# A change to a kernel

A Trainium2 kernel in raw Bass. Each change is traced through the code before it is run; then its result is given, and at the end why.

## The inputs

From the reference program:

~~~python
D_MODEL = 1024
BATCH = 1
SEQ = 512
DEPTH = 1
N_META = 16
GRID_W = 64
Q_BLOCK = 128
HEAD_DIM = 64
ROPE_THETA = 10000.0
EPS = 1e-6
A_HEADS = 8
A_KV_HEADS = 2
A_GROUP = A_HEADS // A_KV_HEADS
A_WIDTH = A_HEADS * HEAD_DIM
A_KV_WIDTH = A_KV_HEADS * HEAD_DIM
B_HEADS = 4
B_VDIM = 2 * HEAD_DIM
B_WIDTH = B_HEADS * B_VDIM
MIX_WIDTH = A_WIDTH + B_WIDTH
IN_WIDTH = A_WIDTH + 2 * A_KV_WIDTH + 3 * B_WIDTH
D_FF = -(-8 * D_MODEL // (3 * 256)) * 256
MLA_HEADS = 8
MLA_Q_RANK = 384
MLA_KV_RANK = 256
MLA_NOPE_DIM = 64
MLA_ROPE_DIM = 32
MLA_V_DIM = 64
MLA_QK_DIM = MLA_NOPE_DIM + MLA_ROPE_DIM
FOX_HEADS = 8
FOX_HEAD_DIM = 64
FOX_WIDTH = FOX_HEADS * FOX_HEAD_DIM
MIX_WIDTH_2 = MLA_HEADS * MLA_V_DIM + FOX_WIDTH
BLOCK_Q = 128
IN_SPLITS = (MLA_Q_RANK, MLA_KV_RANK, MLA_ROPE_DIM, FOX_WIDTH, FOX_WIDTH, FOX_WIDTH, FOX_HEADS)
IN_WIDTH_2 = sum(IN_SPLITS)
PEER_HEADS = 8
N_KEYS = 128
N_EXPERTS = N_KEYS * N_KEYS
PEER_QDIM = 256
PEER_HALF = PEER_QDIM // 2
def setup_inputs(seed=0):
    out = dict(first_inputs(seed))
    for name, value in second_inputs(seed + 1).items():
        if name != "x":
            out[name + "_2"] = value
    return out
def setup_inputs(seed=0):
    import zlib
    import numpy as np
    out = dict(_drawn_inputs(seed))
    spreads = {}
    factors = {'a_q_norm_g': 8.0,
     'a_k_norm_g': 8.0,
     'b_lambda_k1': 8.0,
     'b_lambda_q2': 8.0,
     'b_ada_2': 7.54,
     'norm1_g_2': 8.0,
     'mla_qa_g_2': 8.0,
     'mla_kva_g_2': 8.0,
     'w_uq_2': 2.899,
     'mla_q_g_2': 8.0,
     'mla_k_g_2': 8.0,
     'fox_q_g_2': 8.0,
     'fox_k_g_2': 8.0,
     'norm2_g_2': 8.0}
    for name, (base, spread) in spreads.items():
        noise = np.random.default_rng([zlib.crc32(name.encode()), seed]).standard_normal(out[name].shape)
        drawn = base * np.exp(spread * noise) if base else spread * noise
        out[name] = __import__('jax').numpy.asarray(drawn.astype(out[name].dtype))
    for name, factor in factors.items():
        out[name] = (out[name] * factor).astype(out[name].dtype)
    return out
~~~

## The kernel

This version passes the check below. Parts that the changes do not touch are left out, as marked.

~~~python
from contextlib import ExitStack
import numpy as np
import concourse.bass as bass
from concourse import mybir
ALU = mybir.AluOpType
ACT = mybir.ActivationFunctionType
F32 = mybir.dt.float32
F32R = mybir.dt.float32r
I32 = mybir.dt.int32
U32 = mybir.dt.uint32
AX = mybir.AxisListType
P = 128
D = 1024
KD = D // P
# ... lines 15 to 21 left out
HD = 64
SCALE = HD ** -0.5
LAM_INIT = 0.2
MLA_QK = 96
MLA_SCALE = MLA_QK ** -0.5
QR, KVR = 384, 256
LAT = 680
HEADS2 = 16
PH, TOPK, NKEYS = 8, 16, 128
SLOTS = PH * TOPK
DT = T - 1
DN = DT * P
# ... lines 34 to 41 stand in the diff
UR, VR, GB, RW = 3, 3, 4, 3
NCAND = 16 + 15 * 8
FIRST_ROW, LAST_ROW = 4, NE - AHEAD
LOW = -3.0e38
MASK = -(2.0 ** 100)
CH = 2048
# ... lines 48 to 55 left out
WR = 6
C_G1, C_GF, C_N1, C_N2, C_BADA, C_QA, C_KVA, NCOL = 0, 8, 16, 24, 32, 80, 83, 85
K_ID, K_TRIU, K_MASK, K_ONES, K_IOTA, K_FREQ, NCONST = 0, 128, 256, 384, 512, 528, 544
RA_ROPE, RA_SUB, RA_LAM, NRA = 0, 512, 640, 896
# ... lines 60 to 66 left out
def build(nc, wst, wada, x_in, meta_in, cols_in, rowsa_in, rowsb_in, rope_in, const_in, pos_in,
          subk_in, peer_u, peer_v, out):
    ctx = ExitStack()
    with ctx:
        def sb(name, shape, dt=F32):
            return ctx.enter_context(nc.sbuf_tensor(name, shape, dt))
        def sem(name):
            return ctx.enter_context(nc.semaphore(name))
        def cut(arena, at, *dims):
            n = int(np.prod(dims))
            v = arena[:, at:at + n]
            if len(dims) == 2:
                return v.rearrange("p (a b) -> p a b", a=dims[0])
            if len(dims) == 3:
                return v.rearrange("p (a b c) -> p a b c", a=dims[0], b=dims[1])
            return v
# ... lines 83 to 86 left out
        ps = ctx.enter_context(nc.psum_tensor("ps", [P, 8, 512], F32))
        x = sb("x", [P, T, D])
        big_at = -(-nc.sbuf_base // 32) * 32
        big = sb("big", [P, WR * CH + 4224])
        r2 = sb("r2", [P, 17312])
        r2_at = big_at + 4 * (WR * CH + 4224)
# ... lines 93 to 97 left out
        rowsa = sb("rowsa", [P, NRA - 512])
# ... lines 99 to 106 left out
        ident = const[:, K_ID:K_ID + P]
# ... lines 108 to 112 left out
        ring = cut(big, 0, WR, CH)
        hT = cut(big, WR * CH, KD, KEYS)
# ... lines 115 to 145 left out
        def halves(name, byte, n):
            return nc.alloc_sbuf_tensor_at(name, [P, n], F32R, offset=byte)
        w_hi_f = halves("w_hi", r2_at + 4 * 8192, 2 * CH)
        w_lo_f = halves("w_lo", big_at, WR * CH)
        h_hi_f = halves("h_hi", big_at + 4 * WR * CH, KD * KEYS)
        h_lo_f = halves("h_lo", r2_at + 4 * 13216, KD * 512)
        mid_f = halves("mid", r2_at + 4 * 4096, 2 * CH)
        mid_hi, mid_lo = cut(mid_f, 0, 2, CH), cut(mid_f, 0, KD, 512)
        a_hi_f = halves("a_hi", big_at + 4 * WR * CH, 2 * D)
        a_lo_f = halves("a_lo", big_at + 4 * (WR * CH + 2 * D), 2 * D)
        a_hi, a_lo = cut(a_hi_f, 0, 2, 2, 512), cut(a_lo_f, 0, 2, 2, 512)
        h2_lo_f = halves("h2_lo", r2_at, KD * 512)
        w2_hi_f = halves("w2_hi", big_at + 4 * (WR * CH + 4224 + 17312), 2 * CH)
        h2_lo, w2_hi = cut(h2_lo_f, 0, KD, 512), cut(w2_hi_f, 0, 2, CH)
        o2_hi = cut(h2_lo_f, 0, 2, CH)
        h2_full = cut(r2, 0, KD, 512)
        w_hi, w_lo = cut(w_hi_f, 0, 2, CH), cut(w_lo_f, 0, WR, CH)
# ... lines 163 to 171 left out
        qktok = [[cut(r2, at, 8, MLA_QK), cut(r2, at + 768, 8, MLA_QK)] for at in (12960, 14496)]
# ... lines 173 to 177 left out
        latn = cut(big, WR * CH, 640)
        latT = cut(big, WR * CH + 640, 2, 5 * P)
        msq = cut(big, WR * CH + 1920, 2, 8, MLA_QK)
        rp = cut(big, WR * CH + 3456, 4, 8, 16)
        pair_r = cut(halves("pair_r", big_at + 4 * (WR * CH + 3968), 2 * P), 0, 2, P)
        prob2 = cut(big, WR * CH, 4, 512)
        probT2 = cut(big, WR * CH + 2048, 2, 512)
# ... lines 185 to 198 left out
        keys = cut(r1, 10720, NKEYS)
        r1_at = big_at + 4 * (WR * CH + 4224 + 17312)
        hd_hi = cut(halves("hd_hi", r1_at + 4 * 4096, KD * DN), 0, KD, DN)
        hd_lo = cut(halves("hd_lo", r1_at + 4 * (4096 + KD * DN), KD * DN), 0, KD, DN)
        uraw = cut(r2, 9216, UR, D)
        uT_hi = cut(halves("uT_hi", r2_at + 4 * (9216 + UR * D), D), 0, 2, KD // 2, P)
        uT_lo = cut(halves("uT_lo", r2_at + 4 * (10240 + UR * D), D), 0, 2, KD // 2, P)
        x_flat = x.rearrange("p t d -> p (t d)")
        act_ring = ([x_flat[:, DN * s:DN * s + DN] for s in range(INX)]
                    + [r2[:, DN * (AHEAD - 1 - s):DN * (AHEAD - s)] for s in range(INX, AHEAD)])
# ... lines 209 to 212 left out
        topi = cut(r2, 14912, T, 2 * SLOTS).bitcast(U32)
        besti = cut(r2, 15936, T, SLOTS).bitcast(U32)
        gate = cut(r2, 16448, T, SLOTS)
        gst = cut(r2, 16960, 2, T * PH)
        stage = [cut(big, NKEYS * HT * b, NKEYS, HT) for b in range(2)]
        one = [[cut(r1, CHUNK * P * (2 * b + a), CHUNK, P) for a in range(2)] for b in range(4)]
        slotT = [gates[:, 0, 0:384], gates[:, 0, 384:768], r1[:, 10240:10624]]
        xback = [cut(big, 8192 + D * i, D) for i in range(T)]
        hot = cut(r2, 0, 2, SLOTS, TOPK)
        rank_bits = cut(r2, 14368, 2, SLOTS).bitcast(U32)
        ranks = cut(r2, 14624, 2, SLOTS)
        wrap = cut(big, NKEYS * P, SLOTS)
        topf = cut(r1, 11104, 2, SLOTS)
        picks = [v.rearrange("p (a s) -> p a s", a=2) for v in (gates[:, 0, 768:1024], r1[:, 10848:11104], rowsb[:, 0:256])]
        gring = cut(big, 0, 2, 2 * DT, GB * HT)
        w_of = cut(big, 4096, 2, DN)
        ew_lo = cut(halves("ew_lo", big_at + 4 * 4096, 2 * DN), 0, 2, DN)
        ew_hi = cut(halves("ew_hi", big_at + 4 * (4096 + 2 * DN), 2 * DN), 0, 2, DN)
        v_hi = cut(halves("v_hi", big_at + 4 * 5632, 2 * D), 0, 2, D)
        vraw = cut(r1, 0, VR, D)
        v_lo = cut(halves("v_lo", r1_at, VR * D), 0, VR, D)
# ... lines 234 to 239 stand in the diff
        topf3 = cut(r1, 3392, 2, TOPK)
        wrap3 = cut(r1, 3424, TOPK)
        e3 = cut(r1, 3440, 2, TOPK)
        expf = cut(r1, 3472, TOPK)
        idx = cut(r1, 3488, SLOTS).bitcast(U32)
        dots = cut(r1, 3616, SLOTS)
        wts = cut(r1, 3744, SLOTS)
        u_by_key, v_by_key = (w.rearrange("(a b) d -> a b d", b=NKEYS) for w in (peer_u, peer_v))
        xd = nc.dram_tensor("xd", (T, P, D), F32).ap()
        gd = nc.dram_tensor("gd", (2 * DT, P, NKEYS * HT), F32).ap()
        x_in_s = [sem(f"x_in{t}") for t in range(5)]
        const_in_s, rope_in_s, rowsb_in_s = sem("const_in_s"), sem("rope_in_s"), sem("rowsb_in_s")
# ... lines 252 to 258 stand in the diff
        s_ready, max_ready, exp_done, comb_done, pt_ready, pta_done, ptb_done, av_ready, o_done = (
            sem(n) for n in ("s_ready", "max_ready", "exp_done", "comb_done", "pt_ready", "pta_done",
                             "ptb_done", "av_ready", "o_done"))
        once_act, once_dve = sem("once_act"), sem("once_dve")
        LAM_EXP, C_EXP, LOG, SINES = 1, 2, 3, 4
        LAM_SUMS, LOGITS, LOG_GATES, ANGLES, GATE_SUMS = 1, 2, 3, 4, 5
# ... lines 265 to 279 left out
            sem(n) for n in ("la_rms", "la_n", "la_tr", "la_T", "la_acc", "la_ev"))
        mq_red, mq_rms, mq_tok, mq_tr, mq_ev = (sem(n) for n in ("mq_red", "mq_rms", "mq_tok", "mq_tr", "mq_ev"))
        s2_ready, max2, exp2, pt2, pt2_done, av2, o2_done = (
            sem(n) for n in ("s2_ready", "max2", "exp2", "pt2", "pt2_done", "av2", "o2_done"))
        h2_tr, h2_ev, qp_acc, qp_ev, sk_acc, sk_ev = (
# ... lines 285 to 291 stand in the diff
        v_load = [sem(f"v_load{i}") for i in range(VR)]
        keys_acc, u_tr, u_hi_done, u_lo_done, v_hi_done, v_lo_done = (
            sem(n) for n in ("keys_acc", "u_tr", "u_hi_done", "u_lo_done", "v_hi_done", "v_lo_done"))
        a_acc, a_ready, w_done, ew_hi_done, ew_lo_done, v_acc = (
            sem(n) for n in ("a_acc", "a_ready", "w_done", "ew_hi_done", "ew_lo_done", "v_acc"))
        u_in = [sem(f"u_in{i}") for i in range(RW)]
        v_in = [sem(f"v_in{i}") for i in range(RW)]
        top3, gate3, idx_ready, dots_done, gelu_done, u_row, v_row = (
# ... lines 300 to 305 stand in the diff
        def chunk(eng, c):
            eng.wait_ge(w_load[c % WR], 16 * (c // WR + 1))
        def high_of(c):
            if c < W_GU:
                return (mid_hi if c < W_OUT + 2 else w2_hi)[:, (c - W_OUT) % 2, :]
# ... lines 311 to 330 left out
        for d in range(SLOTS):
# ... lines 332 to 334 left out
        rows3 += [(1, n) for n in range(SLOTS - 24, SLOTS)]
# ... lines 336 to 344 left out
            if n >= 2:
                for q in range(4):
                    eng.wait_ge(g_out[n % 2][q], 16 * (n // 2))
        def gates_out(eng, q):
            for b in range(2):
# ... lines 350 to 355 stand in the diff
        @block.sync
        def _(sp):
            for t in range(T):
                sp.dma_start(x[:, t, :], x_in[t]).then_inc(x_in_s[t], 16)
            for c in range(WR):
                sp.dma_start(ring[:, c, :], wst[c]).then_inc(w_load[c], 16)
            whole = (NCHUNK - WR) // WR
            with sp.Fori(0, whole) as i:
                for c in range(WR):
                    sp.wait_ge(w_used, i * WR + (c + 1))
                    sp.dma_start(ring[:, c, :], wst[bass.ds(i * WR + (WR + c), 1), :, :].rearrange("a p n -> p (a n)")
                                 ).then_inc(w_load[c], 16)
            for c in range(WR * (whole + 1), NCHUNK):
                sp.wait_ge(w_used, c - WR + 1)
                sp.dma_start(ring[:, c % WR, :], wst[c]).then_inc(w_load[c % WR], 16)
            def load_u(j):
                if j >= UR:
                    sp.wait_ge(u_tr, 2 * (j - UR) + 2)
                sp.dma_start(uraw[:, j % UR, :], u_by_key[:, j, :]).then_inc(u_load[j % UR], 16)
# ... lines 375 to 386 left out
            for j in range(UR):
# ... lines 388 to 391 left out
            for j in range(UR, AHEAD):
                load_u(j)
            sp.wait_ge(g_acc, DT * NCH)
            for i in range(VR):
                load_v(i)
            load_u(AHEAD)
            for b in range(2):
                load_gates(b)
            for j in range(AHEAD + 1, AHEAD + UR):
                load_u(j)
            for i in range(NE):
                if i + AHEAD + UR < NE:
                    load_u(i + AHEAD + UR)
# ... lines 405 to 408 left out
                if i == LAST_ROW + 4:
                    sp.wait_ge(u_row, SLOTS)
                    sp.wait_ge(v_row, SLOTS)
# ... lines 412 to 415 left out
            sp.dma_start(out[DT], xback[DT]).then_inc(y_out, 16)
            for t in range(DT):
# ... lines 418 to 421 left out
        def _(pool):
            pool.memset(qz, 0.0).then_inc(setup_pool, 1)
            def split(c):
                chunk(pool, c)
                pool.tensor_copy(high_of(c), ring[:, c % WR, :]).then_inc(w_hi_done, 1)
                pool.wait_ge(w_hi_done, split_no(c))
                pool.tensor_tensor(w_lo[:, c % WR, :], ring[:, c % WR, :], high_of(c).bitcast(F32),
# ... lines 429 to 449 left out
            pool.drain().then_inc(setup_pool, 1)
# ... lines 451 to 462 left out
            for t in range(1, DT):
# ... lines 464 to 466 left out
            for kind, n in rows3:
                rows, got, done, table = ((urows, u_in, u_row, peer_u), (vrows, v_in, v_row, peer_v))[kind]
                if kind == 0 and n % TOPK == 0:
                    pool.wait_ge(idx_ready, n // TOPK + 1)
                if n >= RW:
                    pool.wait_ge(done, n - RW + 1)
# ... lines 473 to 475 left out
        def _(act):
# ... lines 477 to 481 left out
            act.dma_start(rowsa[:], rowsa_in[:, 512:NRA].broadcast_to([P, NRA - 512])).then_inc(rope_in_s, 16)
            act.dma_start(rowsb[:], rowsb_in[:, D:NRB].broadcast_to([P, NRB - D])).then_inc(rowsb_in_s, 16)
            act.dma_start(pos[:], pos_in).then_inc(rowsb_in_s, 16)
            def norm(layer, tiles, junk):
                for t in tiles:
                    o, n = ln_base[layer] + t, rows_of(t)
                    if layer == 0:
                        act.wait_ge(x_in_s[t], 16)
                        if t == 0:
                            act.wait_ge(setup_dve, 1)
# ... lines 492 to 498 left out
                    act.activation(junk[0:n, t % 2, :], src, ACT.Square, scale=1 / 32, bias=zero[0:n, :],
# ... lines 500 to 510 left out
            def pj_evac(j):
# ... lines 512 to 514 left out
                if j == 0:
                    act.wait_ge(setup_pool, 1)
                b = ps[:, j % 4, 0:256].rearrange("p (c n) -> p c n", c=2)
                if n in (0, 1, 3, 4):
                    h = 4 * n if n < 2 else 8 + 4 * (n - 3)
                    act.activation(qz[0:64, h:h + 4:2, s:s + P], b[0:64], ACT.Copy)
                    act.activation(qz[64:P, h + 1:h + 4:2, s:s + P], b[64:P], ACT.Copy).then_inc(pj_ev, 1)
                elif n == 2:
                    act.activation(kTa[:, :, s:s + r], b[:, :, 0:r], ACT.Copy).then_inc(pj_ev, 1)
                else:
                    act.activation(kTb[:, 2 * (n - 5):2 * (n - 5) + 2, s:s + r], b[:, :, 0:r],
                                   ACT.Copy).then_inc(pj_ev, 1)
# ... lines 527 to 549 left out
            def high_part(c):
# ... lines 551 to 553 left out
                act.activation(high_of(c), ring[:, c % WR, :], ACT.Copy).then_inc(w_hi_done, 1)
# ... lines 555 to 562 left out
            def prob_evac(p):
# ... lines 564 to 566 left out
                act.activation(probT[:, p % 2, 0:512], ps[:, 4 + p % 2, :], ACT.Copy).then_inc(pta_done, 1)
# ... lines 568 to 574 left out
            for t in range(T):
                act.wait_ge(sub_sq, t + 1)
                act.activation(ost[:, 1, 4 * t:4 * t + 4], ost[:, 0, 4 * t:4 * t + 4], ACT.Sqrt,
                               bias=eps[:], scale=1 / 128).then_inc(sub_rms, 1)
            def mix_and_norm(first, layer, junk):
                for t in range(T + 1):
                    if t < T:
                        act.wait_ge(mixt_tr, first + t + 1)
                        act.activation(h_hi[:, :, t * P:(t + 1) * P],
                                       ps[:, 0:2, :].rearrange("p a (b n) -> p (a b) n", n=P),
                                       ACT.Copy).then_inc(mixt_ev, 1)
# ... lines 586 to 592 left out
            def high_act(g):
                if g >= 2:
                    act.wait_ge(w_used, W_DOWN + g - 1)
                act.activation(a_hi[:, g % 2], aT[:, 2 * g:2 * g + 2, :], ACT.Copy).then_inc(a_hi_done, 1)
# ... lines 597 to 599 left out
            act.activation(ctmp, crow, ACT.Exp, scale=-1.0, bias=zero[:]).then_inc(once_act, 1)
            for f in range(NF):
# ... lines 602 to 608 left out
                for g in range(2):
                    if f == gate_at[g] + 1:
                        act.wait_ge(gate_acc, g + 1)
                        act.activation(gates[:, g, :].rearrange("p (a b) -> p a b", a=2),
                                       ps[:, 4 + 2 * g:6 + 2 * g, :], ACT.Copy).then_inc(gate_ev, 1)
# ... lines 614 to 624 left out
            def fx_evac(k):
# ... lines 626 to 629 left out
                act.activation(dst[:, h:h + 4, t * P:(t + 1) * P],
                               ps[:, k % 4, :].rearrange("p (a n) -> p a n", a=4), ACT.Copy).then_inc(fx_ev, 1)
            def latent_squares(t):
                for i, (at, n) in enumerate(((0, QR), (QR, KVR))):
                    act.drain()
                    act.activation(lat_junk[:, 0:n], lat[:, t, at:at + n], ACT.Square, scale=n ** -0.5, bias=zero[:],
# ... lines 636 to 639 left out
            for j in range(9 * T):
# ... lines 641 to 646 left out
                if n < 3:
                    first = 256 * ((n + 2) % 3)
                    w = min(256, LAT - first)
                    act.activation(lat[:, t, first:first + w], b[:, 0:w], ACT.Copy)
                elif n < 7:
# ... lines 652 to 655 left out
                    act.activation(fsq, b, ACT.Square, scale=1 / 8, bias=zero[:])
                    act.activation(fraw[:, k % 2, :], b, ACT.Copy)
                else:
                    act.activation(v_fox[:, t, 256 * (n - 7):256 * (n - 6)], b, ACT.Copy)
# ... lines 660 to 675 left out
            act.activation(pair_r[:, 0, :], ident, ACT.Copy)
            act.activation(pair_r[:, 1, :], maskt, ACT.Copy)
            def latent_evac(t):
                for g in range(4):
                    dst = qT_mla if g < 2 else kT_mla
                    act.wait_ge(mq_tr, 4 * t + g + 1)
                    act.activation(dst[0:MLA_QK, 4 * (g % 2):4 * (g % 2) + 4, t * P:(t + 1) * P],
                                   ps[0:MLA_QK, 6 + g % 2, :].rearrange("p (a n) -> p a n", a=4),
                                   ACT.Copy).then_inc(mq_ev, 1)
            for t in range(T):
# ... lines 686 to 695 left out
                act.activation(qtok, ps[:, 2:4, 0:384].rearrange("p a (b n) -> p a b n", n=MLA_QK), ACT.Copy)
                kv = ps[:, 4:6, :].rearrange("p a (b n) -> p (a b) n", n=P)
                act.activation(ktok[:, :, 0:64], kv[:, :, 0:64], ACT.Copy)
                act.activation(v_mla[:, t, :].rearrange("p (h n) -> p h n", h=8), kv[:, :, 64:P], ACT.Copy)
                act.activation(ktok[:, :, 64:96], each(lat[:, t, 640:672], 8), ACT.Copy)
# ... lines 701 to 707 left out
                act.activation(mst[:, 1, t, :], mst[:, 0, t, :], ACT.Sqrt, bias=eps[:],
                               scale=1 / MLA_QK).then_inc(mq_rms, 1)
            latent_evac(T - 1)
            for i in range(T * HEADS2 + 1):
                if i < T * HEADS2:
# ... lines 713 to 716 left out
                    act.activation(prob2[:, i % 4, 0:(t + 1) * P], ps[:, i % 2, 0:(t + 1) * P], ACT.Exp,
                                   scale=MLA_SCALE if h < 8 else SCALE, bias=sst2[:, 1, i:i + 1],
                                   accum_out=sst2[:, 2, i:i + 1])
                    act.drain().then_inc(exp2, 1)
                if i >= 1:
# ... lines 722 to 726 left out
                    act.activation(probT2[:, u % 2, 0:n], ps[:, 2 + u % 2, 0:n], ACT.Copy).then_inc(pt2_done, 1)
            mix_and_norm(T, 3, xn4)
            act.wait_ge(h2_tr, 1)
            act.activation(h2.rearrange("p (a b) -> p a b", a=2), ps[:, 4:6, :], ACT.Copy).then_inc(h2_ev, 1)
            def u_high(s):
                act.wait_ge(u_tr, s + 1)
                if s >= 2:
                    act.wait_ge(a_acc, s - 1)
                act.activation(uT_hi[:, s % 2], ps[:, in_bank(s), :].rearrange("p (k n) -> p k n", k=KD // 2), ACT.Copy
                               ).then_inc(u_hi_done, 1)
            def v_high(i):
# ... lines 738 to 740 left out
                act.activation(v_hi[:, i % 2, :], vraw[:, i % VR, :], ACT.Copy).then_inc(v_hi_done, 1)
            def w_high(i):
                act.wait_ge(w_done, i + 1)
                if i >= 2:
                    act.wait_ge(v_acc, i - 1)
                act.activation(ew_hi[:, i % 2, :], w_of[:, i % 2, :], ACT.Copy).then_inc(ew_hi_done, 1)
            def gelu(j):
# ... lines 748 to 755 stand in the diff
                    if c >= 4:
                        act.wait_ge(sk_acc, c - 3)
                    act.activation(qpT[:, c % 4, :], ps[:, c % 4, :], ACT.Copy).then_inc(qp_ev, 1)
                if c >= 1:
                    act.wait_ge(sk_acc, c)
                    act.activation(scf[:, :, (c - 1) * P:c * P],
                                   ps[:, 4 + (c - 1) % 4, :].rearrange("p (t n) -> p t n", t=T),
                                   ACT.Copy).then_inc(sk_ev, 1)
# ... lines 764 to 785 stand in the diff
                    h, at = n * CHUNK // HT, n * CHUNK % HT
                    if at == 0:
# ... lines 788 to 794 stand in the diff
                        act.wait_ge(g_ev, n + 1)
# ... lines 796 to 809 stand in the diff
                act.wait_ge(top3, h + 1)
                g = gate[:, DT, TOPK * h:TOPK * h + TOPK]
                act.activation(g, g, ACT.Exp, bias=zero[:]).then_inc(gate3, 1)
            def gelu3(h):
                act.wait_ge(dots_done, h + 1)
                d = dots[:, TOPK * h:TOPK * h + TOPK]
                act.activation(d, d, ACT.Gelu_apprx_tanh, bias=zero[:]).then_inc(gelu_done, 1)
            for i in range(NE):
                s = 2 * (i + AHEAD)
                if i + AHEAD - 1 < NE:
                    gelu(i + AHEAD - 1)
                if s + 1 < 2 * NE:
                    u_high(s + 1)
# ... lines 823 to 825 left out
                if s + 2 < 2 * NE:
                    u_high(s + 2)
# ... lines 828 to 833 left out
        def _(v):
            v.memset(zero[:], 0.0)
            v.memset(eps[:], EPS)
            v.drain().then_inc(setup_dve, 1)
            def norm(layer, tiles, buf):
# ... lines 839 to 846 left out
                def evac(t):
# ... lines 848 to 862 left out
                    at = slice(t * P, t * P + n)
                    full, high, low = (h_full if layer == 1 else h2_full)[:, :, at], h_hi[:, :, at], (h_lo if layer == 1 else h2_lo)[:, :, at]
# ... lines 865 to 933 left out
            lq = rowsa[:, RA_LAM - 512:RA_LAM - 256].rearrange("p (a d) -> p a d", a=4)
# ... lines 935 to 944 left out
            def low_part(c):
                v.wait_ge(w_hi_done, split_no(c))
                v.tensor_tensor(w_lo[:, c % WR, :], ring[:, c % WR, :], high_of(c).bitcast(F32),
                                ALU.subtract).then_inc(w_lo_done, 1)
            def mixed_low(first, t, low):
                v.wait_ge(mixt_ev, first + t + 1)
                at = slice(t * P, (t + 1) * P)
                v.tensor_tensor(low[:, :, at], ps[:, 0:2, :].rearrange("p a (b n) -> p (a b) n", n=P),
                                h_hi[:, :, at].bitcast(F32), ALU.subtract).then_inc(mixt_lo, 1)
# ... lines 954 to 976 left out
            def head_out(i):
# ... lines 978 to 984 left out
                else:
                    at = 512 + P * h
# ... lines 987 to 1006 left out
            for t in range(T):
# ... lines 1008 to 1015 left out
                v.scalar_tensor_tensor(out=o, in0=o, scalar=1.0 - LAM_INIT,
                                       in1=each(rowsa[:, 0:P], 4), op0=ALU.mult, op1=ALU.mult).then_inc(mix_ready, 1)
# ... lines 1018 to 1047 left out
            for f in range(NF):
# ... lines 1049 to 1058 left out
                for g in range(2):
                    if f == gate_at[g] - 1:
                        scale = mod[:, 24 * g + KD:24 * g + 2 * KD]
# ... lines 1062 to 1070 left out
            for t in range(T):
                for half in range(2):
                    v.wait_ge(down_acc, 2 * t + half + 1)
                    xs = x[:, t, 512 * half:512 * half + 512]
                    v.tensor_tensor(xs, xs, ps[:, 2 * t + half, :], ALU.add).then_inc(down_add, 1)
# ... lines 1076 to 1128 left out
            v.wait_ge(setup_pool, 2)
            for k in range(17):
# ... lines 1131 to 1137 left out
                if k >= 1:
# ... lines 1139 to 1154 left out
                    at = HD if isk else HD + 1
# ... lines 1156 to 1244 left out
            for t in range(DT):
# ... lines 1246 to 1292 left out
            def rank_hot(a):
                v.tensor_tensor(hot[:, a], over(ranks[:, a, :], TOPK), each(iota, SLOTS), ALU.is_equal)
                return v.drain()
            def tile_ranks(t):
                v.tensor_copy(topf.rearrange("p a s -> p (a s)"), topi[:, t, :])
                pair_ranks(besti[:, t, :], rank_bits, ranks, wrap)
# ... lines 1299 to 1319 left out
            def u_low(s):
                v.wait_ge(u_hi_done, s + 1)
                v.tensor_tensor(uT_lo[:, s % 2], ps[:, in_bank(s), :].rearrange("p (k n) -> p k n", k=KD // 2),
                                uT_hi[:, s % 2].bitcast(F32), ALU.subtract).then_inc(u_lo_done, 1)
# ... lines 1324 to 1327 left out
            def w_mul(i):
# ... lines 1329 to 1331 left out
                v.wait_ge(a_ready, i + 1)
                if i >= 2:
                    v.wait_ge(v_acc, i - 1)
                v.tensor_tensor(w_of[:, i % 2, :].rearrange("p (t n) -> p t n", t=2 * DT), gring[:, b % 2, :, HT * (i % GB):HT * (i % GB) + HT],
                                act_ring[i % AHEAD].rearrange("p (t n) -> p t n", t=2 * DT), ALU.mult).then_inc(w_done, 1)
            def w_low(i):
# ... lines 1338 to 1371 stand in the diff
                                    ALU.is_equal)
                    for k in range(CHUNK):
                        at = CHUNK * c + k
                        mk = v.tensor_scalar(one[n % 4][1][:, k, :], keys, slotT[t][:, P + at:P + at + 1],
                                             slotT[t][:, 2 * P + at:2 * P + at + 1], ALU.is_equal, ALU.mult)
                    mk.then_inc(one_ready, 1)
                    if t < DT - 1 and c == 2:
# ... lines 1379 to 1390 stand in the diff
            w_low(0)
            def picks3(h):
                for a in range(2):
                    v.tensor_copy(topf3[:, a, :], topi[:, DT, SLOTS * a + TOPK * h:SLOTS * a + TOPK * h + TOPK])
                pair_ranks(besti[:, DT, TOPK * h:TOPK * h + TOPK], bits3, ranks3, wrap3)
# ... lines 1396 to 1402 left out
                v.scalar_tensor_tensor(out=expf, in0=e3[:, 0, :], scalar=float(NKEYS), in1=e3[:, 1, :], op0=ALU.mult, op1=ALU.add)
                v.drain()
                v.tensor_copy(idx[:, TOPK * h:TOPK * h + TOPK], expf).then_inc(idx_ready, 1)
            def weights3(h):
                at = slice(TOPK * h, TOPK * h + TOPK)
                s = DT * PH + h
                v.wait_ge(gate3, h + 1)
                v.tensor_reduce(gst[:, 0, s:s + 1], gate[:, DT, at], AX.X, ALU.add)
# ... lines 1411 to 1414 left out
                v.scalar_tensor_tensor(out=wts[:, at], in0=dots[:, at], scalar=gst[:, 1, s:s + 1], in1=gate[:, DT, at],
                                       op0=ALU.mult, op1=ALU.mult)
                v.drain()
            def dot_row(n):
                v.wait_ge(u_in[n % RW], 16 * (n // RW + 1))
                v.tensor_tensor_reduce(out=urows[n % RW], in0=urows[n % RW], in1=h2, scale=1.0, scalar=0.0, op0=ALU.mult,
# ... lines 1421 to 1436 left out
            def finish3():
# ... lines 1438 to 1443 left out
                v.tensor_tensor(xback[DT], xback[DT], yacc[:, 0, :], ALU.add).then_inc(y_ready, 1)
# ... lines 1445 to 1448 left out
            for i in range(NE):
                s = 2 * (i + AHEAD)
# ... lines 1451 to 1453 left out
                if s + 1 < 2 * NE:
                    u_low(s + 1)
# ... lines 1456 to 1460 left out
                if s + 2 < 2 * NE:
                    u_low(s + 2)
                for n in todo[1:]:
                    row3(n)
                for h, part in tops_at(i):
                    if part == 0:
                        key_tops(DT, h)
                        v.drain()
                    elif part == 1:
                        pair_tops(DT, h).then_inc(top3, 1)
# ... lines 1471 to 1476 left out
            for t in range(DT):
# ... lines 1478 to 1483 left out
        def _(pe):
            pe.wait_ge(const_in_s, 32)
            def norm(layer, tiles, buf):
                for t in tiles:
# ... lines 1488 to 1497 left out
                    for k in range(KD):
                        mm = pe.transpose(ps[:, b + k // 4, P * (k % 4):P * (k % 4) + n],
                                          buf[0:n, t % 2, P * k:P * k + P], ident[0:n, 0:n])
                    mm.then_inc(ln_tr, 1)
            norm(0, range(T + 1), xn)
            def linear(c, t, bank, r=P, w=256):
                wt = ring[:, c % WR, :].rearrange("p (k n) -> p k n", k=KD)
# ... lines 1505 to 1508 left out
            def pj_transposes(j):
# ... lines 1510 to 1514 left out
                for c in range(2):
                    mm = pe.transpose(ps[:, j % 4, P * c:P * c + r], tok[0:r, j % 3, P * c:P * c + P], ident[0:r, 0:r])
# ... lines 1517 to 1540 left out
            def prob_transposes(i):
# ... lines 1542 to 1550 left out
                for k in range(T):
                    pe.transpose(ps[:, 4 + i % 2, P * k:P * k + P], pr[:, P * k:P * k + P], ident)
                mm = pe.transpose(ps[0:META, 6 + i % 2, 0:P], pr[:, 512:KEYS], ident)
# ... lines 1554 to 1610 left out
            for f in range(NF):
# ... lines 1612 to 1614 left out
                w_parts = [w.rearrange("p (k u n) -> p k u n", k=KD, u=2)
                           for w in (high_of(W_GU + f), w_lo[:, (W_GU + f) % WR, :])]
# ... lines 1617 to 1623 left out
                if f in gate_at:
                    g = gate_at.index(f)
                    pe.wait_ge(gbc_ready, g + 1)
                    for k in range(KD):
                        mm = pe.matmul(ps[:, 4 + 2 * g + k // 4, P * (k % 4):P * (k % 4) + P], gbc[:, k, :], ident,
# ... lines 1629 to 1632 left out
            for f in range(NF):
# ... lines 1634 to 1636 left out
                w_parts = [w.rearrange("p (j n) -> p j n", j=2) for w in (high_of(c), w_lo[:, c % WR, :])]
                for t in range(T):
                    for half in range(2):
                        for i, (w, a) in enumerate(passes(w_parts, (a_hi[:, g % 2], a_lo[:, g % 2]))):
                            mm = pe.matmul(ps[:, 2 * t + half, :], a[:, f % 2, t * P:(t + 1) * P],
                                           w[:, f % 2, 512 * half:512 * half + 512],
# ... lines 1643 to 1648 left out
            def fx_transposes(k):
# ... lines 1650 to 1653 left out
                for c in range(4):
                    mm = pe.transpose(ps[:, k % 4, P * c:P * c + P], buf[:, c, :], ident)
# ... lines 1656 to 1683 left out
            uq = [ring[:, (W_LAT + k // 2) % WR, 768 * (k % 2):768 * (k % 2) + 768] for k in range(3)]
            ukv = ring[:, (W_LAT + 2) % WR, :].rearrange("p (k n) -> p k n", k=2)
            pe.wait_ge(fx_ev, 16)
            pe.wait_ge(p2_ev, 9 * T)
            def latent_out(t):
                for g in range(4):
# ... lines 1690 to 1693 left out
                    for c in range(4):
                        mm = pe.transpose(ps[0:MLA_QK, 6 + g % 2, P * c:P * c + P], buf[:, 4 * (g % 2) + c, :], ident)
                    mm.then_inc(mq_tr, 1)
            for t in range(T):
                pe.wait_ge(la_n, t + 1)
                for k in range(5):
                    bank, at = (0, P * k) if k < 3 else (1, P * (k - 3))
                    mm = pe.transpose(ps[:, bank, at:at + P], latn[:, P * k:P * k + P], ident)
# ... lines 1702 to 1706 left out
                for half in range(2):
                    for k in range(3):
                        pe.matmul(ps[:, 2 + half, 0:384], lT[:, k, :], uq[k][:, 384 * half:384 * half + 384],
                                  start=(k == 0), stop=(k == 2))
                for half in range(2):
                    for k in range(2):
                        mm = pe.matmul(ps[:, 4 + half, :], lT[:, 3 + k, :], ukv[:, k, 512 * half:512 * half + 512],
# ... lines 1714 to 1721 left out
            for i in range(NU + 2):
# ... lines 1723 to 1732 left out
                if 1 <= i <= NU:
# ... lines 1734 to 1737 left out
                    for k in range(u // HEADS2 + 1):
                        mm = pe.transpose(ps[:, 2 + u % 2, P * k:P * k + P], prob2[:, u % 4, P * k:P * k + P], ident)
# ... lines 1740 to 1754 left out
            for k in range(KD):
                mm = pe.transpose(ps[:, 4 + k // 4, P * (k % 4):P * (k % 4) + P], hT[:, k, DT * P:T * P], ident)
            mm.then_inc(h2_tr, 1)
            pe.wait_ge(subk_in_s, 16)
            for c in range(17):
                if c < 16:
# ... lines 1761 to 1764 left out
                    wt = ring[:, w % WR, :].rearrange("p (k n) -> p k n", k=KD)
# ... lines 1766 to 1768 left out
                    mm.then_inc(qp_acc, 1)
# ... lines 1770 to 1781 left out
            def u_transposes(s):
                if s >= 2 * NE:
                    return
                j, half = s // 2, s % 2
                if half == 0:
                    pe.wait_ge(u_load[j % UR], 16 * (j // UR + 1))
# ... lines 1788 to 1811 stand in the diff
                for t in tiles:
                    for half in range(2):
                        for n, (vv, w) in enumerate(passes((v_hi[:, i % 2], v_lo[:, i % VR]), (ew_hi[:, i % 2], ew_lo[:, i % 2]))):
                            mm = pe.matmul(ps[:, 2 + 2 * t + half, :], w[:, P * t:P * t + P], vv[:, 512 * half:512 * half + 512],
                                           start=(i == 0 and n == 0), stop=(i == NE - 1 and n == 2))
                if tiles[-1] == DT - 1:
                    mm.then_inc(v_acc, 1)
            def slot_transposes(t):
                pe.wait_ge(picks_ready, t + 1)
                if t >= 1:
                    pe.wait_ge(slot_ready, t)
                for k, src in enumerate((picks[t][:, 0, :], picks[t][:, 1, :], gate[:, t, :])):
                    mm = pe.transpose(ps[:, 2, P * k:P * k + P], src, ident)
                mm.then_inc(slot_tr, 1)
            pe.wait_ge(qp_ev, 16)
            pe.wait_ge(sk_ev, 16)
# ... lines 1828 to 1854 stand in the diff
                    u_transposes(s + 1)
                    experts_out(i, [0])
                    hidden(s)
                    u_transposes(s + 2)
                    experts_out(i, [1, 2])
                    hidden(s + 1)
                else:
                    experts_out(i, [0, 1, 2])
def _chunks(w, np):
    k, n = w.shape
    w = np.pad(w, ((0, 0), (0, -n % 256)))
    return w.reshape(k // P, P, -1, 256).transpose(2, 1, 0, 3).reshape(-1, P, CH)
def kernel(**inputs):
# ... lines 1868 to 1873 left out
    gu = _np.stack([g["w_gate"][0], g["w_up"][0]]).reshape(2, KD, P, NF, P).transpose(3, 2, 1, 0, 4).reshape(NF, P, CH)
    down = g["w_down"][0].reshape(NF // 2, 2, P, D).transpose(0, 2, 1, 3).reshape(NF // 2, P, CH)
# ... lines 1876 to 1879 left out
    uq01 = _np.pad(_np.concatenate([uq[0], uq[1]], axis=1), ((0, 0), (0, CH - 1536)))
    uq2 = _np.pad(uq[2], ((0, 0), (0, CH - 768)))
    ukv = g["w_ukv_2"].reshape(2, P, D).transpose(1, 0, 2).reshape(P, CH)
# ... lines 1883 to 1893 left out
    rowsa = _np.concatenate([*gains, g["b_subln_g"][0], g["b_lambda_q1"][0], g["b_lambda_k1"][0], g["b_lambda_q2"][0],
# ... lines 1895 to 1917 left out
    arrays = {
        "wst": wst, "wada": wada, "x_in": g["x"].reshape(T, P, D), "meta_in": g["meta_tokens"], "cols_in": cols,
        "rowsa_in": rowsa, "rowsb_in": rowsb, "rope_in": rope, "const_in": const,
        "pos_in": g["positions_2"].reshape(T, P).T,
        "subk_in": g["sub_keys_2"].reshape(16, NKEYS, P).transpose(2, 0, 1).reshape(P, CH),
# ... lines 1923 to 1932 left out
~~~

## The check

Each version is built for the chip and then run in the instruction-level simulator with its race detector on. The run must end, and the outputs must be finite and agree with the reference within bounds. A version can fail by a data race, a semaphore race, a deadlock, NaN or inf, wrong values, a read of memory that it has not written, or a refusal by the build. The simulator fills memory that was never written with NaN and refuses most reads of bytes that still belong to an earlier tile.

## Change 1, to the kernel above

~~~diff
--- before.py
+++ after.py
@@ -34,8 +34,8 @@
 NE = NKEYS
 AHEAD = 26
 INX = 10
-FIRST = 11
-EVERY = 8
+FIRST = 9
+LAST = AHEAD - 3
 HT = P // 2
 CHUNK = 4
 NCH = P // CHUNK
@@ -234,6 +234,7 @@
         urows = [cut(big, 8192 + D * i, D) for i in range(RW)]
         vrows = [cut(big, 8192 + D * (RW + i), D) for i in range(RW)]
         yacc = cut(big, 8192 + 2 * RW * D, 2, D)
+        minus = halves("minus", big_at + 4 * (WR * CH + 4096), P)[:]
         hot3 = cut(r1, 3072, TOPK, 16)
         ranks3 = cut(r1, 3328, 2, TOPK)
         bits3 = cut(r1, 3360, 2, TOPK).bitcast(U32)
@@ -252,7 +253,7 @@
         crow_in_s, subk_in_s = sem("crow_in_s"), sem("subk_in_s")
         w_load = [sem(f"w_load{i}") for i in range(WR)]
         w_used = sem("w_used")
-        setup_pool, setup_dve, rope_ready = sem("setup_pool"), sem("setup_dve"), sem("rope_ready")
+        setup_pool, setup_dve = sem("setup_pool"), sem("setup_dve")
         ln_rms, ln_xn, ln_tr, ln_hT = sem("ln_rms"), sem("ln_xn"), sem("ln_tr"), sem("ln_hT")
         pj_acc, pj_raw, pj_red, pj_rms, pj_tok, pj_tr, pj_ev = (
             sem(n) for n in ("pj_acc", "pj_raw", "pj_red", "pj_rms", "pj_tok", "pj_tr", "pj_ev"))
@@ -285,7 +286,7 @@
             sem(n) for n in ("h2_tr", "h2_ev", "qp_acc", "qp_ev", "sk_acc", "sk_ev"))
         hd_ready, top_done, gate_exp, picks_ready, slot_tr, slot_ready = (
             sem(n) for n in ("hd_ready", "top_done", "gate_exp", "picks_ready", "slot_tr", "slot_ready"))
-        keys_equal, one_ready, g_acc, g_ev = (sem(n) for n in ("keys_equal", "one_ready", "g_acc", "g_ev"))
+        one_ready, g_acc, g_ev = (sem(n) for n in ("one_ready", "g_acc", "g_ev"))
         g_out = [[sem(f"g_out{b}{q}") for q in range(4)] for b in range(2)]
         g_in = [sem(f"g_in{i}") for i in range(2)]
         u_load = [sem(f"u_load{i}") for i in range(UR)]
@@ -300,6 +301,7 @@
             sem(n) for n in ("top3", "gate3", "idx_ready", "dots_done", "gelu_done", "u_row", "v_row"))
         y_ready, y_out, x_out, x_back = sem("y_ready"), sem("y_out"), sem("x_out"), sem("x_back")
         ranks_ready, hot_ready = sem("ranks_ready"), sem("hot_ready")
+        minus_ready, u_less = sem("minus_ready"), sem("u_less")
         pj_jobs = [(n, t) for n in range(9) for t in range(T + (n in (2, 5, 6, 7, 8)))]
         QK = sum(n < 7 for n, _ in pj_jobs)
         ln_base = [0, 5, 9, 13]
@@ -350,6 +352,12 @@
                 eng.wait_ge(g_out[b][q], 16 * DT)
         def in_bank(s):
             return 3 if s % 2 and s < 2 * AHEAD else 1
+        def acc_bank(j):
+            return 4 if j % 2 == 0 and j < AHEAD else 0
+        HALVES = 2 * (LAST - FIRST)
+        def halves_after(n):
+            done = [2 * FIRST + HALVES * m // (DT * NCH) for m in (n, n + 1)]
+            return range(done[0], done[1])
         def each_pick(a):
             return topf[:, a, :].rearrange("p (h r) -> p h r", h=PH).unsqueeze(2).broadcast_to([P, PH, TOPK, TOPK])
         block = ctx.enter_context(nc.Block())
@@ -748,8 +756,14 @@
                 act.wait_ge(a_acc, 2 * j + 2)
                 if j >= AHEAD:
                     act.wait_ge(w_done, j - AHEAD + 1)
-                act.activation(act_ring[j % AHEAD], ps[:, 0, 0:DN], ACT.Gelu_apprx_tanh,
+                act.activation(act_ring[j % AHEAD], ps[:, acc_bank(j), 0:DN], ACT.Gelu_apprx_tanh,
                                bias=zero[:]).then_inc(a_ready, 1)
+            def u_rest(s):
+                act.wait_ge(u_less, s + 1)
+                if s >= 2:
+                    act.wait_ge(a_acc, s - 1)
+                act.activation(uT_lo[:, s % 2], ps[:, in_bank(s), :].rearrange("p (k n) -> p k n", k=KD // 2), ACT.Copy
+                               ).then_inc(u_lo_done, 1)
             for c in range(17):
                 if c < 16:
                     act.wait_ge(qp_acc, c + 1)
@@ -764,22 +778,28 @@
             def slots_evac(t):
                 act.wait_ge(slot_tr, t + 1)
                 act.activation(slotT[t], ps[:, 2, 0:384], ACT.Copy).then_inc(slot_ready, 1)
-            def hidden_evac(j):
-                u_high(2 * j + 1)
-                u_high(2 * j + 2)
-                gelu(j)
+            def half_evac(s):
+                if s + 1 < 2 * AHEAD:
+                    u_rest(s + 1)
+                if s % 2 and s < 2 * AHEAD - 1:
+                    gelu(s // 2)
+                if s + 2 <= 2 * AHEAD:
+                    u_high(s + 2)
             def gate_exps(t):
                 act.wait_ge(top_done, 8 * DT - DT + t + 1)
                 act.activation(gate[:, t, :], gate[:, t, :], ACT.Exp, bias=zero[:]).then_inc(gate_exp, 1)
+            act.wait_ge(qp_acc, 16)
+            act.activation(minus, ident, ACT.Copy, scale=-1.0).then_inc(minus_ready, 1)
             act.wait_ge(x_out, 16 * T)
             u_high(0)
-            for j in range(9):
-                hidden_evac(j)
-                if j in (5, 6, 7):
-                    gate_exps(j - 5)
-            slots_evac(0)
-            for j in range(9, FIRST):
-                hidden_evac(j)
+            u_high(1)
+            u_rest(0)
+            for s in range(2 * FIRST):
+                half_evac(s)
+                if s in (11, 13, 15):
+                    gate_exps((s - 11) // 2)
+                if s == 15:
+                    slots_evac(0)
             for t in range(DT):
                 for c in range(NCH):
                     n = t * NCH + c
@@ -788,7 +808,7 @@
                         stage_free(act, h)
                     act.wait_ge(g_acc, n + 1)
                     act.activation(stage[h % 2][:, :, at:at + CHUNK].rearrange("p e t -> p t e"),
-                                   ps[:, 4 + n % 4, :].rearrange("p (t e) -> p t e", t=CHUNK), ACT.Copy).then_inc(g_ev, 1)
+                                   ps[:, 5 + n % 3, :].rearrange("p (t e) -> p t e", t=CHUNK), ACT.Copy).then_inc(g_ev, 1)
                     if t < DT - 1 and c == 16:
                         slots_evac(t + 1)
                     if at + CHUNK == HT:
@@ -796,14 +816,10 @@
                         for q in range(4):
                             act.dma_start(gd[h][:, 32 * HT * q:32 * HT * q + 32 * HT],
                                           stage[h % 2][:, 32 * q:32 * q + 32, :].rearrange("p e t -> p (e t)")).then_inc(g_out[h % 2][q], 16)
-                    if n % EVERY == EVERY - 1:
-                        hidden_evac(FIRST + n // EVERY)
-            for j in range(FIRST + DT * NCH // EVERY, AHEAD):
-                if j < AHEAD - 1:
-                    hidden_evac(j)
-                else:
-                    u_high(2 * j + 1)
-                    u_high(2 * j + 2)
+                    for s in halves_after(n):
+                        half_evac(s)
+            for s in range(2 * LAST, 2 * AHEAD):
+                half_evac(s)
             w_high(0)
             v_high(0)
             def gate_exp3(h):
@@ -1338,34 +1354,21 @@
                 v.wait_ge(ew_hi_done, i + 1)
                 v.tensor_tensor(ew_lo[:, i % 2, :], w_of[:, i % 2, :], ew_hi[:, i % 2, :].bitcast(F32),
                                 ALU.subtract).then_inc(ew_lo_done, 1)
-            def hidden_low(steps):
-                for j in steps:
-                    u_low(2 * j + 1)
-                    u_low(2 * j + 2)
             for h in range(PH):
                 v.wait_ge(sk_ev, 2 * h + 2)
                 for t in range(DT):
                     key_tops(t, h)
                     v.drain()
                     pair_tops(t, h).then_inc(top_done, 1)
-                    u = DT * h + t - 16
-                    if u == 0:
-                        u_low(0)
-                    if u >= 0:
-                        hidden_low([u])
             tile_ranks(0)
-            hidden_low([8])
             v.wait_ge(keys_acc, 1)
             v.tensor_scalar(keys, ps[:, 2, 0:NKEYS], 1.0, None, ALU.subtract)
             v.drain()
             tile_picks(0)
-            hidden_low([9])
             for t in range(DT):
                 v.wait_ge(slot_ready, t + 1)
                 for c in range(NCH):
                     n = t * NCH + c
-                    if n == 3:
-                        hidden_low([10])
                     if n >= 4:
                         v.wait_ge(g_acc, n - 3)
                     v.tensor_tensor(one[n % 4][0], each(keys, CHUNK), over(slotT[t][:, CHUNK * c:CHUNK * c + CHUNK], NKEYS),
@@ -1379,12 +1382,7 @@
                         tile_ranks(t + 1)
                     if t < DT - 1 and c == 6:
                         tile_picks(t + 1)
-                    j = FIRST + n // EVERY - 1
-                    if n > EVERY and n % EVERY == 1:
-                        u_low(2 * j + 1)
-                    if n > EVERY and n % EVERY == 2:
-                        u_low(2 * j + 2)
-            hidden_low(range(FIRST + DT * NCH // EVERY - 1, AHEAD))
+            u_low(2 * AHEAD)
             gates_out(v, 1)
             w_mul(0)
             v_low(0)
@@ -1788,24 +1786,36 @@
                 before = s - 2 if s <= 2 * AHEAD else s - 1
                 if before >= 0:
                     pe.wait_ge(u_lo_done, before + 1)
+                alone = s >= 2 * AHEAD
                 for k in range(KD // 2):
                     at = P * (KD // 2 * half + k)
-                    mm = pe.transpose(ps[:, in_bank(s), P * k:P * k + P], uraw[:, j % UR, at:at + P], ident)
+                    mm = pe.matmul(ps[:, in_bank(s), P * k:P * k + P], uraw[:, j % UR, at:at + P], ident, is_transpose=True,
+                                   start=(k == 0 or alone), stop=(k == KD // 2 - 1 or alone))
                 mm.then_inc(u_tr, 1)
-            def hidden(s):
+            def hidden(s, ks=range(KD // 2)):
                 j, half = s // 2, s % 2
-                pe.wait_ge(u_lo_done, s + 1)
-                if half == 0 and j:
-                    pe.wait_ge(a_ready, j)
-                for k in range(KD // 2):
+                if ks[0] == 0:
+                    pe.wait_ge(u_lo_done, s + 1)
+                    free = j if j >= AHEAD else j - 1
+                    if half == 0 and free > 0:
+                        pe.wait_ge(a_ready, free)
+                for k in ks:
                     for i, (w, h) in enumerate(passes((uT_hi[:, s % 2], uT_lo[:, s % 2]), (hd_hi, hd_lo))):
-                        mm = pe.matmul(ps[:, 0, 0:DN], w[:, k, :], h[:, KD // 2 * half + k, :],
+                        mm = pe.matmul(ps[:, acc_bank(j), 0:DN], w[:, k, :], h[:, KD // 2 * half + k, :],
                                        start=(half == 0 and k == 0 and i == 0), stop=(half == 1 and k == KD // 2 - 1 and i == 2))
-                mm.then_inc(a_acc, 1)
-            def experts_in(j):
-                for half in range(2):
-                    u_transposes(2 * j + half + 1)
-                    hidden(2 * j + half)
+                if ks[-1] == KD // 2 - 1:
+                    mm.then_inc(a_acc, 1)
+            def u_rest(s):
+                pe.wait_ge(u_hi_done, s + 1)
+                pe.matmul(ps[:, in_bank(s), :], minus, uT_hi[:, s % 2].rearrange("p k n -> p (k n)"),
+                          start=False, stop=True, skip_group_check=True).then_inc(u_less, 1)
+            def half_in(s):
+                hidden(s, range(KD // 4))
+                if s + 1 < 2 * AHEAD:
+                    u_rest(s + 1)
+                hidden(s, range(KD // 4, KD // 2))
+                if s + 2 <= 2 * AHEAD:
+                    u_transposes(s + 2)
             def experts_out(i, tiles):
                 pe.wait_ge(v_lo_done, i + 1)
                 pe.wait_ge(ew_lo_done, i + 1)
@@ -1828,27 +1838,30 @@
             pe.wait_ge(hd_ready, DT)
             pe.matmul(ps[:, 2, 0:NKEYS], ones, triu, start=True, stop=True).then_inc(keys_acc, 1)
             u_transposes(0)
-            for j in range(9):
-                experts_in(j)
-            slot_transposes(0)
-            for j in range(9, FIRST):
-                experts_in(j)
+            u_transposes(1)
+            pe.wait_ge(minus_ready, 1)
+            u_rest(0)
+            for s in range(2 * FIRST):
+                half_in(s)
+                if s == 15:
+                    slot_transposes(0)
             for t in range(DT):
                 for c in range(NCH):
                     n = t * NCH + c
                     pe.wait_ge(one_ready, n + 1)
-                    if n >= 4:
-                        pe.wait_ge(g_ev, n - 3)
+                    if n >= 3:
+                        pe.wait_ge(g_ev, n - 2)
                     for k in range(CHUNK):
-                        mm = pe.matmul(ps[:, 4 + n % 4, P * k:P * k + P], one[n % 4][0][:, k, :], one[n % 4][1][:, k, :],
+                        mm = pe.matmul(ps[:, 5 + n % 3, P * k:P * k + P], one[n % 4][0][:, k, :], one[n % 4][1][:, k, :],
                                        start=True, stop=True)
                     mm.then_inc(g_acc, 1)
                     if t < DT - 1 and c == 16:
                         slot_transposes(t + 1)
-                    if n % EVERY == EVERY - 1:
-                        experts_in(FIRST + n // EVERY)
-            for j in range(FIRST + DT * NCH // EVERY, AHEAD):
-                experts_in(j)
+                    for s in halves_after(n):
+                        half_in(s)
+            for s in range(2 * LAST, 2 * AHEAD):
+                half_in(s)
+            pe.wait_ge(a_ready, AHEAD - 1)
             for i in range(NE):
                 s = 2 * (i + AHEAD)
                 if i + AHEAD < NE:
~~~

### Trace

1. Hunks in order.
   - `FIRST` goes from 11 to 9, `EVERY` is dropped, and `LAST = AHEAD - 3` = 23.
   - `minus` is a new F32R view `[P, 128]` at `big_at + 4 * (WR * CH + 4096)`.
   - `rope_ready` and `keys_equal` are dropped; `minus_ready` and `u_less` are new.
   - `acc_bank` gives bank 4 or 0; `HALVES` = 28; `halves_after` is new.
   - ACT: `gelu` reads `acc_bank(j)`; `u_rest` writes `uT_lo` and increments `u_lo_done`; `half_evac` replaces `hidden_evac`; `minus` is written; the gate evacuation uses banks 5 to 7.
   - DVE: all `hidden_low` calls go; only `u_low(2 * AHEAD)` stays before the last loop.
   - PE: transposes for s < `2 * AHEAD` become one group per bank; `hidden` is split; `u_rest` adds `minus` times `uT_hi` into the input bank; gate matmuls use `5 + n % 3`; a wait on `a_ready` is added.

2. Startup order: can it deadlock? PE issues `u_transposes(0)` (bank 1), `u_transposes(1)` (bank 3), then `u_rest(0)`, which waits `u_hi_done` 1. ACT issues `u_high(0)`, `u_high(1)` (`u_tr` 1 and 2), then `u_rest(0)` (`u_less` 1), giving `u_lo_done` 1. PE `half_in(0)`: `hidden(0)` needs `u_lo_done` 1; `u_rest(1)` needs `u_hi_done` 2; the second half gives `a_acc` 1; `u_transposes(2)` needs `u_lo_done` 1. ACT `half_evac(0)`: `u_rest(1)` needs `u_less` 2; `u_high(2)` needs `u_tr` 3 and `a_acc` 1. Every wait is met by an earlier instruction.

3. Middle trip, s = 15. ACT runs `gate_exps(0..2)` after s = 11, 13, 15, waiting `top_done` 22 to 24, which DVE now reaches without any u work. PE then runs `slot_transposes(0)`, waiting `picks_ready` 1; DVE needs the exps and `keys_acc`. ACT `half_evac(15)` needs `u_tr` 18, from `u_transposes(17)` inside `half_in(15)`, before the slot transposes. No cycle.

4. Last trips. `halves_after(95)` ends at 18 + 28 = 46 = `2 * LAST`, so s = 0..51 are each covered once. At s = 50 ACT does `u_rest(51)` and `u_high(52)`; at s = 51 neither, and gelu is skipped. DVE `u_low(52)` waits `u_hi_done` 53. Could its increment meet PE's wait for `u_lo_done` 52? `u_hi_done` 53 follows `u_rest(51)` on ACT, which the Trainium skill's PSUM page calls a strict FIFO queue. The counts hold.

5. PSUM banks. Hidden sums alternate 4 and 0; `free = j - 1`, so j = 2 waits `a_ready` 1, the gelu of j = 0 that read bank 4. Gate matmuls at `5 + n % 3` wait `g_ev` n - 2, which is the evacuation of n - 3. Score products used bank 4 earlier, and PE holds `sk_ev` 16 first. Before the experts write banks 2 to 7, `pe.wait_ge(a_ready, AHEAD - 1)` = 25 covers gelu(24), the last on bank 4. Up to s = 52, banks 1 and 3 are refilled only after `u_lo_done` of s - 2, and ACT's residual copy is that bank's last reader.

6. Accumulation onto transposed data. The k = 0 transpose has start, clearing the bank's bits; the next three lack it and overwrite clear columns. An fp32 transpose sets its bits, so `u_rest` with `start=False` adds minus uT_hi: the bank becomes raw minus high. The output is 512 fp32, exactly one bank, and both operands are F32R. Numerically it replaces the DVE subtraction, provided `minus` stays -I.

7. Does `minus` keep its bytes? `WR * CH` = 6 × 2048 = 12288, so it covers floats 16384 to 16511 of `big`, whose size is 16512. It fits. Neighbours, in floats:
   - `hT` starts at 12288 and was read by the query projections; ACT waits `qp_acc` 16.
   - `stage` is 2 × 128 × 64 = 16384, ending at 16384: disjoint.
   - `yacc` is 8192 + 6144 = 14336 to 16384: disjoint.
   - `wrap = cut(big, NKEYS * P, SLOTS)` starts at 128 × 128 = 16384 and has 128 floats: 16384 to 16511. This is byte for byte the same range.

8. Are both live together? `wrap` is handed to `pair_ranks(besti[:, t, :], rank_bits, ranks, wrap)` in `tile_ranks(t)`. The body is left out, but nothing else printed fills `wrap`, and it stands beside the scratch results `rank_bits` and `ranks`, so the DVE call has to write it before using it. `tile_ranks(0)` runs after the top loop, `tile_ranks(1)` at t = 0, c = 2, and `tile_ranks(2)` in tile 1. PE reads `minus` in every `u_rest(s)` for s = 0 to 51, through the last gate chunk and beyond.

9. Does anything order them? DVE before `tile_ranks(0)` has waited `sk_ev` 16 and its own drains; the printed lines show no wait on `minus_ready`, `u_less` or anything later from PE's u stream. The removed `hidden_low` calls waited `u_hi_done`, and they are gone. PE's `u_rest` waits `u_hi_done` only, an ACT count. Thus DVE's write to `wrap` is unordered against PE's reads for s up to 16. ACT's own write of `minus` is likewise unordered with it: that write comes after ACT's 16th `sk_ev`, just the count DVE waits for.

10. Consequence beyond the race: after `tile_ranks(1)` the `one_ready` chain orders the write before later `u_rest` reads, so from then on the matrix is rank scratch and every low part is wrong. Wrong values would follow, but the detector meets the unordered accesses first.

11. Other moved uses. `hot` covers r2 0 to 4095, and `act_ring` slots 15 and up lie partly in it. gelu(15) now comes at s = 31, n = 47, after `g_acc` 48, hence after `tile_picks(2)` at n = 38: closed. `uT_lo` is now written earlier, at r2 13312 to 14335; the scratch of `key_tops` is left out, so that cannot be judged.

12. Weighing: semaphores, banks and counts hold. The fault is the shared range of `minus` and `wrap`, with PE and ACT against DVE unordered. A data race is forecast, with wrong values behind it.

Verdict before the run: it fails with a data race (chance of passing: 5 in 100).

### Result

The version failed with a data race.

~~~text
RaceCondition: Single-core race (core 0)
WRITE(big) without proper synchronization with prior op READ(minus_67) which is PE instruction #5395, but this WRITE is only synchronized with PE instructions through #5276.
Prior Instruction I-19620 :  PE Matmult wait:S[u_hi_done]>=8 out=[dt.float32@ps_set+1536:[[4096, 128], [1, 512]]] in=[dt.float32r@uT_hi_61_set+512:[[1024, 128], [1, 512]], dt.float32r@minus_67_set:[[128, 128], [1, 128]]] start_tensor_calc=False stop_tensor_calc=True tile_size=(128, 128) tile_position=(0, 0)  update:S[u_less]++1
Current Instruction I-9612 : DVE TensorScalarPtr out=[dt.float32@big_set+16384:[[16512, 128], [1, 128]]] in=[dt.float32@r2_set+14624:[[17312, 128], [1, 128]], 1, 8] op0=AluOpType.is_equal reverse0=False op1=AluOpType.mult reverse1=False apply_transpose=False is_tensor_scalar_addr=False is_scalar_tensor_tensor=False is_tensor_tensor_scan=False negate_second_output=False 
~~~

## Trying a fix

Steps 7 to 9 found it: the DVE write at `big` 16384 is `wrap`, PE #5395 is `u_rest(7)` reading `minus`, and DVE is synchronized only through #5276. `wrap` needs other bytes; r2 4096 to 4223 lie past `hot`, inside `act_ring` slot 15, unwritten until `gelu(15)`.

~~~diff
--- before.py
+++ after.py
@@ -222,5 +222,5 @@
         rank_bits = cut(r2, 14368, 2, SLOTS).bitcast(U32)
         ranks = cut(r2, 14624, 2, SLOTS)
-        wrap = cut(big, NKEYS * P, SLOTS)
+        wrap = cut(r2, 4096, SLOTS)
         topf = cut(r1, 11104, 2, SLOTS)
         picks = [v.rearrange("p (a s) -> p a s", a=2) for v in (gates[:, 0, 768:1024], r1[:, 10848:11104], rowsb[:, 0:256])]
~~~

`minus` then has its 128 floats alone. `gelu(15)` comes at n = 47, behind `g_acc` 48 and so behind `tile_ranks(2)` at n = 34; slot 14 starts at 4224. The scores that likely lay there are consumed before `tile_ranks(0)`. The risk is a left-out view on those floats, or a second fault such as numerics of the PE subtraction that the race hid. The printed spans favour a pass. Chance of passing: 80 in 100.

The patched version passed the check.

The patched version passed, so the simulator met no race or wrong value; it was not run on a chip. The patch cures the fault and gives up no overlap. The forecast's "`minus` then has its 128 floats alone" is false: `pair_r`'s second half and the ends of `hT` and `h_hi` share them, all used earlier. That r2 4096 was free, with the scores consumed, was partly guessed from left-out lines.

## Why change 1 failed

The bytes an arena view covers decide the case, and `cut` and `halves` take bare offsets, so nothing keeps two views apart. A new view that stays live needs floats whose other users are all ordered before or after it.

Before the change, the printed lines give those floats no long-lived user in the expert stage: `wrap` was DVE scratch, and the low parts were subtracted on the DVE without a matrix. The change put an operand of every `u_rest` there and took away the DVE's waits on the u stream that came before its rank calls.

A run on the chip would be harmed too: the Trainium skill's overview calls unsynchronised concurrent access to one memory a real hazard, and here rank scratch replaces the negated identity (chip not run).

The trace in hindsight. The forecast was right. Step 7 found the shared floats and steps 8 and 9 the missing order; the reported read, s = 7, lies within step 9's "for s up to 16". That bound holds for `tile_ranks(0)` only: by the printed lines `tile_ranks(1)`, at n = 2, has waited only `slot_ready` 1, so it is also unordered against `u_rest(17)` and `u_rest(18)`, which PE issues after `slot_transposes(0)`. In the same way `tile_ranks(2)`, at n = 34, has waited only `g_acc` 31, and is unordered against `u_rest(27)`, which PE issues after chunk 30, and `u_rest(28)`, which it issues after chunk 34.

Step 10 dates the scratch too late: PE's wait for `picks_ready` 1 in `slot_transposes(0)` already puts the write of `tile_ranks(0)` before `u_rest(17)`. The wrong values that it forecasts were not observed, since the run stopped at the race. Step 7's list leaves out `h_hi`, whose end covers the same floats as the end of `hT`, and `pair_r`, whose second half is the same floats, filled earlier by ACT; the patched version left both there and passed. Step 8 inferred the write from the left-out body of `pair_ranks`; the message confirms it.

Step 9's second pair, ACT writing `minus` against the DVE, is not in the message; the patch removes it too. Step 3 rests partly on left-out `tile_picks` waits. The pass of the patched version settles, for the simulator, the semaphores, banks and numerics of steps 2 to 6 and the `uT_lo` doubt that step 11 left open. It also bears on step 11's ordering of `gelu(15)`, on which the new place of `wrap` relies.

To carry over. When a change places a new long-lived view in an arena by its own offset, turn every other view of that arena into start and end floats, and for each overlap find what orders the two lifetimes, scratch included.
